# A change to a kernel

A Trainium2 kernel in Tile. Each change is traced through the code before it is run; then its result is given, and at the end why.

## The inputs

From the reference program:

~~~python
D_MODEL = 1024
BATCH = 1
SEQ = 512
DEPTH = 2
N_MIXERS = 2
N_MLSTM_LAYERS = (DEPTH + 1) // 2
N_CONV_LAYERS = DEPTH // 2
M_HEADS = 4
M_DV = D_MODEL // M_HEADS
M_DQK = M_DV // 2
M_QK_WIDTH = 2 * M_HEADS * M_DQK
M_V_WIDTH = M_HEADS * M_DV
M_IN_WIDTH = M_QK_WIDTH + M_V_WIDTH + M_V_WIDTH + 2 * M_HEADS
M_CONV_K = 4
M_CHUNK = 64
FGATE_BIAS = 3.0
C_KERNEL = 31
D_FF = 2816
F_CONV_K = 3
EPS = 1e-6
kernel_name = "hybrid_mlstm_conformer_convffn"
_first_inputs = setup_inputs
_narrow_inputs = setup_inputs
~~~

The reference program's inputs, by name, type and shape:

~~~text
x: float32 [1, 512, 1024]
norm_mix: float32 [2, 1024]
norm_ffn: float32 [2, 1024]
norm_final: float32 [1024]
m_w_in: float32 [1, 1024, 3080]
m_conv_w: float32 [1, 4, 1024]
m_conv_b: float32 [1, 1024]
m_b_gates: float32 [1, 8]
m_head_norm: float32 [1, 1024]
m_w_out: float32 [1, 1024, 1024]
c_w_in: float32 [1, 1024, 2048]
c_b_in: float32 [1, 2048]
c_dw_w: float32 [1, 31, 1024]
c_dw_b: float32 [1, 1024]
c_ln_g: float32 [1, 1024]
c_ln_b: float32 [1, 1024]
c_w_out: float32 [1, 1024, 1024]
c_b_out: float32 [1, 1024]
f_w_up: float32 [2, 1024, 5632]
f_conv_w: float32 [2, 3, 5632]
f_conv_b: float32 [2, 5632]
f_w_down: float32 [2, 2816, 1024]
~~~

## The kernel

This version passes the check below.

~~~python
import numpy as np
from contextlib import ExitStack
import concourse.bass as bass
import concourse.tile as tile
from concourse import mybir
from concourse.masks import make_identity
from concourse._compat import with_exitstack
F32 = mybir.dt.float32
F32R = mybir.dt.float32r
AF = mybir.ActivationFunctionType
ALU = mybir.AluOpType
P = 128
T = 512
D = 1024
KD = D // P
FF = 2816
NF = FF // P
NH = 4
DV = 256
NTB = T // P
CK = 31
EPS = 1e-6
QSCALE = 128.0 ** -0.5
NEG = -1.0e30
NPH = 4
NTAU = T // NPH
NJ = (CK + 2 * NPH - 3) // NPH
GR = 68
_COLS = {}
_off = 0
for _n, _w in [("norm_mix", 16), ("norm_ffn", 16), ("norm_final", 8), ("mconv_w", 32),
               ("mconv_b", 8), ("head_norm", 8), ("c_b_in", 16), ("dw_w", 8 * CK),
               ("dw_b", 8), ("ln_g", 8), ("ln_b", 8), ("c_b_out", 8),
               ("fconv_w", 2 * 44 * 3), ("fconv_b", 88), ("b_gates", 1)]:
    _COLS[_n] = _off
    _off += _w
NPAR = _off
@with_exitstack
def hybrid_trunk(ctx, tc, x_in, par_in, tph_in, wg_in, wv_in, wqk_in, wo_in, mout_in, cin_in,
                 cout_in, up_in, down_in, out):
    nc = tc.nc
    V, A, G, PE = nc.vector, nc.scalar, nc.gpsimd, nc.tensor
    const = ctx.enter_context(tc.tile_pool(name="const", bufs=1))
    wraw = ctx.enter_context(tc.tile_pool(name="wraw", bufs=4))
    wsp = ctx.enter_context(tc.tile_pool(name="wsp", bufs=3))
    work = ctx.enter_context(tc.tile_pool(name="work", bufs=1))
    psum = ctx.enter_context(tc.tile_pool(name="psum", bufs=6, space=bass.MemoryType.PSUM))
    psms = ctx.enter_context(tc.tile_pool(name="psms", bufs=2, space=bass.MemoryType.PSUM))
    uid = [0]
    def nm(s):
        uid[0] += 1
        return f"{s}_{uid[0]}"
    def bank():
        return psum.tile([P, T], F32, tag="mm", name=nm("mm"))
    def small():
        return psms.tile([P, T], F32, tag="ms", name=nm("ms"))
    par = const.tile([P, NPAR], F32, name="par")
    nc.scalar.dma_start(out=par[:, :16], in_=par_in[:, :16])
    def pcol(name, i):
        o = _COLS[name] + i
        return par[:, o : o + 1]
    xall = const.tile([P, KD, T], F32, name="xall")
    xt = [xall[:, m, :] for m in range(KD)]
    ident = const.tile([P, P], F32, name="ident")
    make_identity(nc, ident)
    ones = const.tile([P, P], F32, name="ones")
    G.memset(ones, 1.0)
    invd = const.tile([P, P], F32, name="invd")
    G.memset(invd, 1.0 / D)
    onesr = const.tile([P, P], F32R, name="onesr")
    A.copy(onesr, ones)
    invdr = const.tile([P, P], F32R, name="invdr")
    A.copy(invdr, invd)
    mhalf = const.tile([P, 4], F32, name="mhalf")
    G.memset(mhalf, -0.5)
    seq = []
    for h in range(2):
        for u in range(4):
            seq.append((wv_in[h, u], 1024))
        if h == 0:
            seq.append((wg_in, KD * 36))
    for what in "q0 o0 o1 q1 o2 o3 q2 o4 q3 o5 o6 o7".split():
        i = int(what[1])
        if what[0] == "q":
            seq += [(wqk_in[i], 1024), (wqk_in[4 + i], 1024)]
        else:
            seq.append((wo_in[i], 1024))
    for m in range(8):
        seq.append((mout_in[m], 1024))
    def ffn_units(l):
        for j in range(NF):
            seq.append((up_in[l, j], 1024))
            seq.append((up_in[l, NF + j], 1024))
        for m in range(8):
            for k0, k1 in ((0, 8), (8, 16), (16, 22)):
                seq.append((down_in[l, m, :, k0 * P : k1 * P], (k1 - k0) * P))
    ffn_units(0)
    for j in range(8):
        seq += [(cin_in[j], 1024), (cin_in[8 + j], 1024)]
    for m in range(8):
        seq.append((cout_in[m], 1024))
    ffn_units(1)
    st = {"dma": 0, "split": 0, "get": 0}
    raws, splits = {}, {}
    def feed_to(ndma, nsplit):
        while st["dma"] < min(ndma, len(seq)):
            i = st["dma"]
            ap, n = seq[i]
            r = wraw.tile([P, 1024], F32, tag="wr", name=f"wr{i}")
            nc.sync.dma_start(out=r[:, :n], in_=ap)
            raws[i] = r
            st["dma"] += 1
        while st["split"] < min(nsplit, len(seq)):
            i = st["split"]
            n = seq[i][1]
            r = raws.pop(i)
            hi = wsp.tile([P, 1024], F32R, tag="wh", name=f"wh{i}")
            lo = wsp.tile([P, 1024], F32R, tag="wl", name=f"wl{i}")
            st["last"] = A.copy(hi[:, :n], r[:, :n])
            V.tensor_tensor(out=lo[:, :n], in0=r[:, :n], in1=hi[:, :n], op=ALU.subtract)
            splits[i] = (hi, lo)
            st["split"] += 1
    def next_unit():
        i = st["get"]
        feed_to(i + 4, i + 2)
        st["get"] += 1
        return splits.pop(i)
    def mm3(ps, lh, ll, rh, rl, start, stop):
        PE.matmul(ps, lh, rh, start=start, stop=False)
        PE.matmul(ps, lh, rl, start=False, stop=False)
        PE.matmul(ps, ll, rh, start=False, stop=stop)
    xh = [None] * KD
    xl = [None] * KD
    class Norm:
        acc = None
    def norm_split(m, g):
        x = xt[m]
        xh[m] = const.tile([P, T], F32R, tag=f"xh{m}", name=nm(f"xh{m}"))
        xl[m] = const.tile([P, T], F32R, tag=f"xl{m}", name=nm(f"xl{m}"))
        A.mul(xh[m], x, g)
        V.scalar_tensor_tensor(out=xl[m], in0=x, scalar=g, in1=xh[m].bitcast(F32),
                               op0=ALU.mult, op1=ALU.subtract)
    def norm_prep(nrm, m, g):
        norm_split(m, g)
        norm_sq(nrm, m, slice(0, T))
    def norm_sq(nrm, m, c):
        if m == 0 and c.start == 0:
            nrm.acc = work.tile([P, T], F32, tag="acc", name=nm("acc"))
        if m == 0:
            A.activation(nrm.acc[:, c], xt[m][:, c], AF.Square)
            return
        sq = work.tile([P, T], F32, tag="tmp", name=nm("sq"), bufs=4)
        A.activation(sq[:, c], xt[m][:, c], AF.Square)
        e = G if m < KD - 1 else V
        e.tensor_tensor(out=nrm.acc[:, c], in0=nrm.acc[:, c], in1=sq[:, c], op=ALU.add)
    def blocks(t, c):
        return t[:, c].rearrange("p (a b) -> p a b", b=P)
    def to_rows(src, c, tag):
        nb = (c.stop - c.start) // P
        dg = work.tile([P, T], F32, tag="tmp", name=nm("dg"), bufs=4)
        V.tensor_tensor(out=blocks(dg, c), in0=src,
                        in1=ident[:].unsqueeze(1).to_broadcast([P, nb, P]), op=ALU.mult)
        r4 = work.tile([P, NTB], F32, tag=tag, name=nm(tag))
        V.tensor_reduce(out=r4[:, :nb], in_=blocks(dg, c), op=ALU.add, axis=mybir.AxisListType.X)
        return r4
    def from_rows(r4, nb, pb):
        hl = work.tile([P, 2, NTB], F32R, tag="hl", name=nm("hl"))
        V.tensor_copy(hl[:, 0, :nb], r4[:, :nb])
        V.tensor_tensor(out=hl[:, 1, :nb], in0=r4[:, :nb], in1=hl[:, 0, :nb], op=ALU.subtract)
        for i in range(2):
            dg = work.tile([P, NTB, P], F32R, tag="tmp", name=nm("dgr"), bufs=4)
            v = V.tensor_tensor(out=dg[:, :nb], in0=ident[:].unsqueeze(1).to_broadcast([P, nb, P]),
                            in1=hl[:, i, :nb].bitcast(F32).unsqueeze(2).to_broadcast([P, nb, P]),
                            op=ALU.mult)
            PE.matmul(pb, onesr, dg[:, :nb].rearrange("p a b -> p (a b)"), start=i == 0, stop=i == 1)
        return v
    def col_mean(ps, t, c, w):
        h = work.tile([P, T], F32R, tag="tmp", name=nm("ch"), bufs=4)
        l = work.tile([P, T], F32R, tag="tmp", name=nm("cl"), bufs=4)
        A.copy(h[:, c], t[:, c])
        V.tensor_tensor(out=l[:, c], in0=t[:, c], in1=h[:, c], op=ALU.subtract)
        PE.matmul(ps, w, h[:, c], start=True, stop=False)
        PE.matmul(ps, w, l[:, c], start=False, stop=True)
    def rsqrt4(r4, nb, tag):
        o4 = work.tile([P, NTB], F32, tag=tag, name=nm(tag))
        G.tensor_tensor(out=o4[:, :nb], in0=r4[:, :nb], in1=mhalf[:, :nb], op=ALU.pow)
        return o4
    def row_sums(ps, ts, c, w):
        nb = (c.stop - c.start) // P
        for i, t in enumerate(ts):
            for b in range(nb):
                s = slice(c.start + b * P, c.start + (b + 1) * P)
                PE.matmul(ps[:, 2 * b : 2 * b + 2], t[:, s], w[:, :2], start=i + b == 0,
                          stop=i == len(ts) - 1 and b == nb - 1)
    def norm_rows(nrm, c):
        n = c.stop - c.start
        ps = small()
        col_mean(ps[:, :n], nrm.acc, c, invdr)
        r4 = to_rows(ps[:, :n].rearrange("p (a b) -> p a b", b=P), c, "ms4")
        V.tensor_scalar(out=r4[:, : n // P], in0=r4[:, : n // P], scalar1=EPS, scalar2=None,
                        op0=ALU.add)
        return rsqrt4(r4, n // P, "rs4")
    hooks = []
    def run_hook():
        if hooks:
            hooks.pop(0)()
    def norm_finish(nrm):
        def first():
            rs["mid"] = norm_rows(nrm, slice(0, T))
        def second():
            rs["r4"] = rs["mid"]
            pb = small()
            from_rows(rs["r4"], NTB, pb)
            rs["b"] = work.tile([P, T], F32, tag="rsb", name=nm("rsb"))
            A.copy(rs["b"], pb)
        hooks.extend([first, second])
    rs = {}
    nrm = Norm()
    first = wraw.tile([P, 1024], F32, tag="wr", name="wr0")
    for c in range(2):
        cs = slice(c * T, c * T + T)
        nc.sync.dma_start(out=first[:, cs], in_=seq[0][0][:, cs])
        nc.sync.dma_start(out=xt[c], in_=x_in[c])
    for m in range(2, KD):
        nc.sync.dma_start(out=xt[m], in_=x_in[m])
    hi = wsp.tile([P, 1024], F32R, tag="wh", name="wh0")
    lo = wsp.tile([P, 1024], F32R, tag="wl", name="wl0")
    for c in range(2):
        cs = slice(c * T, c * T + T)
        A.copy(hi[:, cs], first[:, cs])
        V.tensor_tensor(out=lo[:, cs], in0=first[:, cs], in1=hi[:, cs], op=ALU.subtract)
        norm_split(c, pcol("norm_mix", c))
    splits[0] = (hi, lo)
    st["dma"] = st["split"] = 1
    feed_to(2, 1)
    nc.scalar.dma_start(out=par[:, 16:], in_=par_in[:, 16:])
    for m in range(2, 4):
        norm_split(m, pcol("norm_mix", m))
    feed_to(4, 2)
    for m in range(4, KD):
        norm_split(m, pcol("norm_mix", m))
    feed_to(4, 3)
    with tc.issue_after(st["last"].ins):
        for m in range(KD):
            norm_sq(nrm, m, slice(0, T))
    norm_finish(nrm)
    mctx = ExitStack()
    mp = mctx.enter_context(tc.tile_pool(name="mlstm", bufs=1))
    fm = mp.tile([P, 5 * P], F32, name="fm")
    G.memset(fm, NEG)
    G.affine_select(out=fm[:, P : 2 * P], in_=fm[:, P : 2 * P], pattern=[[1, P]], base=0,
                    channel_multiplier=-1, compare_op=ALU.not_equal, fill=0.0)
    self_ = mp.tile([GR, 2 * NH, P], F32, tag="hn", name="self", bufs=2)
    G.memset(self_, 0.0)
    for b, base in ((0, -64), (NH, -32 + NH)):
        G.affine_select(out=self_[:, b : b + NH, :], in_=self_[:, b : b + NH, :],
                        pattern=[[1, NH], [0, P]], base=64 if b == 0 else 32,
                        channel_multiplier=-1, compare_op=ALU.not_equal, fill=1.0)
    sel = mp.tile([GR, 2 * NH, P], F32R, name="sel")
    A.copy(sel, self_)
    st4 = mp.tile([GR, T], F32, name="st4")
    G.memset(st4, 0.0)
    VW = DV + 2
    vh = [mp.tile([P, NTB, VW], F32R, tag=f"vgh{h}", name=f"vh{h}") for h in range(NH)]
    vl = [mp.tile([P, NTB, VW], F32R, tag=f"vgl{h}", name=f"vl{h}") for h in range(NH)]
    for h in range(NH):
        V.memset(vh[h][:, :, DV:VW].bitcast(F32), 1.0)
        V.memset(vl[h][:, :, DV:VW].bitcast(F32), 0.0)
    def v_pair(hp):
        pv = [bank() for _ in range(NTB)]
        for u in range(4):
            wh, wl = next_unit()
            for kk in range(2):
                k = 2 * u + kk
                c = slice(kk * T, (kk + 1) * T)
                for tb in range(NTB):
                    s = slice(tb * P, (tb + 1) * P)
                    mm3(pv[tb], xh[k][:, s], xl[k][:, s], wh[:, c], wl[:, c], k == 0, k == KD - 1)
                if k >= 6:
                    run_hook()
        return pv
    def v_store(hp, pv):
        for tb in range(NTB):
            for i in range(2):
                h = 2 * hp + i
                o = vh[h][:, tb, :DV]
                src = pv[tb][:, i * DV : (i + 1) * DV]
                A.mul(o, src, rs["r4"][:, tb : tb + 1])
                V.scalar_tensor_tensor(out=vl[h][:, tb, :DV], in0=src,
                                       scalar=rs["r4"][:, tb : tb + 1], in1=o.bitcast(F32),
                                       op0=ALU.mult, op1=ALU.subtract)
    pv = v_pair(0)
    wgh, wgl = next_unit()
    pg = small()
    for k in range(KD):
        c = slice(k * 36, (k + 1) * 36)
        mm3(pg[:36, :], wgh[:, c], wgl[:, c], xh[k], xl[k], k == 0, k == KD - 1)
    v_store(0, pv)
    V.tensor_tensor(out=pg[:36, :], in0=pg[:36, :], in1=rs["b"][:36, :], op=ALU.mult)
    A.activation(st4[:36, :], pg[:36, :], AF.Identity,
                 bias=par[:36, _COLS["b_gates"] : _COLS["b_gates"] + 1])
    gt = [mp.tile([36, T], F32, tag="se", name=f"gt{i}", bufs=4)[32:36, :] for i in range(4)]
    zf, (ga, gu, gl, gr) = st4[32:36, :], gt
    V.scalar_tensor_tensor(out=ga, in0=zf, scalar=-1.0, in1=zf, op0=ALU.mult, op1=ALU.max)
    A.activation(ga, ga, AF.Exp, scale=-1.0)
    V.tensor_scalar(out=gu, in0=ga, scalar1=1.0, scalar2=None, op0=ALU.add)
    A.activation(gl, gu, AF.Ln)
    A.activation(gr, gl, AF.Exp, scale=-1.0)
    V.scalar_tensor_tensor(out=gu, in0=gu, scalar=-1.0, in1=ga, op0=ALU.add, op1=ALU.subtract)
    V.tensor_tensor(out=gu, in0=gu, in1=gr, op=ALU.mult)
    V.tensor_tensor(out=gl, in0=gl, in1=gu, op=ALU.subtract)
    lfr = mp.tile([4, T], F32, tag="cv", name="lfr", bufs=2)
    V.scalar_tensor_tensor(out=lfr, in0=zf, scalar=0.0, in1=gl, op0=ALU.min, op1=ALU.subtract)
    A.copy(st4[64:68, :], lfr)
    V.tensor_tensor_scan(st4[32:36, :], lfr, st4[0:4, :], 0.0, ALU.add, ALU.max)
    sth = mp.tile([GR, T], F32R, name="sth")
    stl = mp.tile([GR, T], F32R, name="stl")
    A.copy(sth, st4)
    V.tensor_tensor(out=stl, in0=st4, in1=sth, op=ALU.subtract)
    v_store(1, v_pair(1))
    pt = small()
    for tb in range(NTB):
        PE.transpose(pt[:, tb * GR : (tb + 1) * GR], st4[:, tb * P : (tb + 1) * P], ident[:GR, :GR])
    ptv = pt[:, : NTB * GR].rearrange("p (a b) -> p a b", a=NTB)
    li4 = mp.tile([P, NTB, NH], F32, name="li4")
    emn = mp.tile([P, NTB, NH], F32, name="emn")
    V.tensor_copy(li4, ptv[:, :, 0:4])
    A.activation(emn, ptv[:, :, 32:36], AF.Exp, scale=-1.0)
    def conv_taps(u, t, w, k):
        for s in range(1, k):
            V.scalar_tensor_tensor(out=t[:, s:], in0=u[:, : T - s], scalar=w(k - 1 - s),
                                   in1=t[:, s:], op0=ALU.mult, op1=ALU.add)
    def proj(units, ps):
        wh, wl = units
        for k in range(KD):
            c = slice(k * P, (k + 1) * P)
            mm3(ps, wh[:, c], wl[:, c], xh[k], xl[k], k == 0, k == KD - 1)
            if k == 5:
                run_hook()
    def qk_block(m):
        ps = bank()
        proj(next_unit(), ps)
        V.tensor_tensor(out=ps, in0=ps, in1=rs["b"], op=ALU.mult)
        t = mp.tile([P, T], F32, tag="cv", name=nm("cv"), bufs=2)
        A.activation(t, ps, AF.Identity, scale=pcol("mconv_w", m * 4 + 3), bias=pcol("mconv_b", m))
        conv_taps(ps, t, lambda i: pcol("mconv_w", m * 4 + i), 4)
        A.activation(t, t, AF.Silu)
        a = mp.tile([P, T], F32R, tag="qkh", name=nm("qkh"), bufs=4)
        b = mp.tile([P, T], F32R, tag="qkl", name=nm("qkl"), bufs=4)
        A.copy(a, t)
        V.tensor_tensor(out=b, in0=t, in1=a, op=ALU.subtract)
        return a, b
    sig = [None] * 8
    def o_block(m):
        ps = bank()
        proj(next_unit(), ps)
        V.tensor_tensor(out=ps, in0=ps, in1=rs["b"], op=ALU.mult)
        sig[m] = mp.tile([P, T], F32, tag="sig", name=nm("sig"), bufs=4)
        A.activation(sig[m], ps, AF.Sigmoid)
    T0 = [0, 128, 256, 256]
    def att_decay(h):
        plf, pm = small(), small()
        for p, i in ((plf, h), (pm, NH + h)):
            PE.matmul(p, sel[:, i, :], sth, start=True, stop=False)
            PE.matmul(p, sel[:, i, :], stl, start=False, stop=True)
        es = []
        for i in range(NTB):
            t0 = T0[i]
            w = T - t0
            o = P + t0 - i * P
            e = mp.tile([P, T], F32, tag="se", name=nm("se"), bufs=4)
            V.tensor_tensor_scan(e[:, :w], plf[:, t0:], fm[:, o : o + w], NEG, ALU.add, ALU.max)
            es.append((i, t0, w, e))
        for i, t0, w, e in es:
            V.scalar_tensor_tensor(out=e[:, :w], in0=e[:, :w], scalar=li4[:, i, h : h + 1],
                                   in1=pm[:, t0:], op0=ALU.add, op1=ALU.subtract)
            A.activation(e[:, :w], e[:, :w], AF.Exp)
        return es
    def att_scores(es, q, k):
        qh, ql = q
        kh, kl = k
        res = []
        for i, t0, w, e in es:
            ps = bank()
            s = slice(i * P, (i + 1) * P)
            mm3(ps[:, :w], kh[:, s], kl[:, s], qh[:, t0:], ql[:, t0:], True, True)
            V.scalar_tensor_tensor(out=e[:, :w], in0=ps[:, :w], scalar=QSCALE, in1=e[:, :w],
                                   op0=ALU.mult, op1=ALU.mult)
            a = mp.tile([P, w], F32R, tag=f"sh{i}", name=nm("sh"))
            b = mp.tile([P, w], F32R, tag=f"sl{i}", name=nm("sl"))
            A.copy(a[:, :w], e[:, :w])
            V.tensor_tensor(out=b[:, :w], in0=e[:, :w], in1=a[:, :w], op=ALU.subtract)
            res.append((a, b, t0))
        return res
    gh, gl_ = [], []
    def att_out(h, S):
        hn = mp.tile([P, NTB, DV], F32, tag="hn", name=nm("hn"), bufs=2)
        sc = mp.tile([P, 3, NTB], F32, tag="sc", name=nm("sc"), bufs=2)
        ssq, dn, rr = sc[:, 0], sc[:, 1], sc[:, 2]
        pvs = []
        for j in range(NTB):
            pv = bank()
            for i in range(j + 1):
                a, b, t0 = S[i]
                s = slice(j * P - t0, (j + 1) * P - t0)
                mm3(pv[:, :VW], a[:, s], b[:, s], vh[h][:, i, :], vl[h][:, i, :], i == 0, i == j)
            den, d1 = pv[:, DV : DV + 1], dn[:, j : j + 1]
            V.scalar_tensor_tensor(out=d1, in0=den, scalar=-1.0, in1=emn[:, j, h : h + 1],
                                   op0=ALU.mult, op1=ALU.max)
            V.tensor_tensor(out=d1, in0=den, in1=d1, op=ALU.max)
            scr = mp.tile([P, DV], F32, tag="scr", name=nm("scr"))
            A.activation(scr, pv[:, :DV], AF.Square, scale=DV ** -0.5,
                         accum_out=ssq[:, j : j + 1])
            pvs.append(pv)
        V.tensor_tensor(out=dn, in0=dn, in1=dn, op=ALU.mult)
        V.scalar_tensor_tensor(out=rr, in0=dn, scalar=EPS, in1=ssq, op0=ALU.mult, op1=ALU.add)
        rn = rsqrt4(rr, NTB, "rn")
        for j in range(NTB):
            A.mul(hn[:, j, :], pvs[j][:, :DV], rn[:, j : j + 1])
        return h, hn
    def att_close(h, hn):
        th = mp.tile([P, 2, T], F32R, tag=f"vgh{h}", name=f"gh{h}")
        tl = mp.tile([P, 2, T], F32R, tag=f"vgl{h}", name=f"gl{h}")
        for c in range(2):
            ch = 2 * h + c
            gh.append(th[:, c, :])
            gl_.append(tl[:, c, :])
            pt = bank()
            for j in range(NTB):
                PE.transpose(pt[:, j * P : (j + 1) * P], hn[:, j, c * P : (c + 1) * P], ident)
            V.scalar_tensor_tensor(out=pt, in0=pt, scalar=pcol("head_norm", ch), in1=sig[ch],
                                   op0=ALU.mult, op1=ALU.mult)
            A.copy(gh[ch], pt)
            V.tensor_tensor(out=gl_[ch], in0=pt, in1=gh[ch], op=ALU.subtract)
    def qk(h):
        return qk_block(h), qk_block(4 + h)
    E = att_decay(0)
    q = qk(0)
    o_block(0)
    o_block(1)
    S = att_scores(E, *q)
    E = att_decay(1)
    q = qk(1)
    H0 = att_out(0, S)
    o_block(2)
    o_block(3)
    S = att_scores(E, *q)
    att_close(*H0)
    E = att_decay(2)
    q = qk(2)
    H1 = att_out(1, S)
    o_block(4)
    S = att_scores(E, *q)
    att_close(*H1)
    E = att_decay(3)
    q = qk(3)
    H2 = att_out(2, S)
    o_block(5)
    S = att_scores(E, *q)
    att_close(*H2)
    o_block(6)
    H3 = att_out(3, S)
    o_block(7)
    att_close(*H3)
    def out_proj(srch, srcl, bias, g):
        nrm = Norm()
        w2 = next_unit(), next_unit()
        p2 = bank(), bank()
        for k in range(KD):
            c = slice(k * P, (k + 1) * P)
            for (wh, wl), ps in zip(w2, p2):
                mm3(ps, wh[:, c], wl[:, c], srch[k], srcl[k], k == 0, k == KD - 1)
        for m in range(8):
            if m < 2:
                ps = p2[m]
            else:
                ps = bank()
                wh, wl = next_unit()
                for k in range(KD):
                    c = slice(k * P, (k + 1) * P)
                    mm3(ps, wh[:, c], wl[:, c], srch[k], srcl[k], k == 0, k == KD - 1)
            if bias is None:
                V.tensor_tensor(out=xt[m], in0=ps, in1=xt[m], op=ALU.add)
            else:
                V.scalar_tensor_tensor(out=xt[m], in0=ps, scalar=pcol(bias, m), in1=xt[m],
                                       op0=ALU.add, op1=ALU.add)
            norm_prep(nrm, m, pcol(*g(m)))
        norm_finish(nrm)
    out_proj(gh, gl_, None, lambda m: ("norm_ffn", m))
    mctx.close()
    def ffn(l, g=None, last=False):
        fctx = ExitStack()
        fp = fctx.enter_context(tc.tile_pool(name=nm("ffn"), bufs=1))
        yh = fp.tile([P, NF, T], F32R, name=nm("yh"))
        yl = fp.tile([P, NF, T], F32R, name=nm("yl"))
        for j in range(NF):
            pa, pb = bank(), bank()
            proj(next_unit(), pa)
            proj(next_unit(), pb)
            ta = fp.tile([P, T], F32, tag="ta", name=nm("ta"), bufs=2)
            tb = fp.tile([P, T], F32, tag="tb", name=nm("tb"), bufs=2)
            both = ((pa, ta, l * 44 + j), (pb, tb, l * 44 + NF + j))
            for ps, t, m in both:
                V.tensor_tensor(out=ps, in0=ps, in1=rs["b"], op=ALU.mult)
                A.activation(t, ps, AF.Identity, scale=pcol("fconv_w", m * 3 + 2),
                             bias=pcol("fconv_b", m))
            for s in (1, 2):
                for ps, t, m in both:
                    V.scalar_tensor_tensor(out=t[:, s:], in0=ps[:, : T - s],
                                           scalar=pcol("fconv_w", m * 3 + 2 - s),
                                           in1=t[:, s:], op0=ALU.mult, op1=ALU.add)
            A.activation(ta, ta, AF.Silu)
            V.tensor_tensor(out=ta, in0=ta, in1=tb, op=ALU.mult)
            A.copy(yh[:, j, :], ta)
            V.tensor_tensor(out=yl[:, j, :], in0=ta, in1=yh[:, j, :], op=ALU.subtract)
        nrm = Norm()
        for m in range(8):
            ps = bank()
            if last and m == KD - 1:
                units = [next_unit() for _ in range(3)]
                for i in range(5, KD - 1):
                    A.mul(xt[i], xt[i], pcol("norm_final", i))
                def finish(p2, c2):
                    V.tensor_tensor(out=xt[m][:, c2], in0=p2[:, :256], in1=xt[m][:, c2], op=ALU.add)
                    sq = work.tile([P, T], F32, tag="tmp", name=nm("sq"), bufs=4)
                    A.activation(sq[:, c2], xt[m][:, c2], AF.Square)
                    A.mul(xt[m][:, c2], xt[m][:, c2], pcol("norm_final", m))
                    yield
                    pr = small()
                    row_sums(pr, (nrm.acc, sq), c2, invd)
                    r4 = work.tile([P, NTB], F32, tag="ms4", name=nm("ms4"))
                    V.tensor_scalar(out=r4[:, :2], in0=pr[:, 0:4:2], scalar1=EPS, scalar2=None,
                                    op0=ALU.add)
                    r4 = rsqrt4(r4, 2, "rs4")
                    yield
                    pb = small()
                    from_rows(r4, 2, pb[:, :256])
                    rb = work.tile([P, 256], F32, tag="rsb", name=nm("rsb"))
                    A.copy(rb, pb[:, :256])
                    for i in (0, 5, 1, 6, 2, 7, 3, 4):
                        if i >= 5:
                            G.tensor_tensor(out=xt[i][:, c2], in0=xt[i][:, c2], in1=rb, op=ALU.mult)
                        else:
                            V.scalar_tensor_tensor(out=xt[i][:, c2], in0=xt[i][:, c2],
                                                   scalar=pcol("norm_final", i), in1=pb[:, :256],
                                                   op0=ALU.mult, op1=ALU.mult)
                    for i0, i1, q in ((0, 3, nc.sync), (3, 6, nc.scalar), (6, 8, nc.sync)):
                        q.dma_start(out=out[i0:i1].rearrange("m p t -> p m t")[:, :, c2],
                                    in_=xall[:, i0:i1, c2])
                pend = iter(())
                for hf in range(2):
                    c2 = slice(hf * 256, hf * 256 + 256)
                    p2 = ps if hf == 0 else bank()
                    for k in range(NF):
                        wh, wl = units[k // 8]
                        c = slice((k % 8) * P, (k % 8 + 1) * P)
                        mm3(p2[:, :256], wh[:, c], wl[:, c], yh[:, k, c2], yl[:, k, c2],
                            k == 0, k == NF - 1)
                        if k in (3, 17):
                            next(pend, None)
                    for _ in pend:
                        pass
                    pend = finish(p2, c2)
                    next(pend)
                for _ in pend:
                    pass
                break
            for k0, k1 in ((0, 8), (8, 16), (16, 22)):
                wh, wl = next_unit()
                for k in range(k0, k1):
                    c = slice((k - k0) * P, (k - k0 + 1) * P)
                    mm3(ps, wh[:, c], wl[:, c], yh[:, k, :], yl[:, k, :], k == 0, k == NF - 1)
            V.tensor_tensor(out=xt[m], in0=ps, in1=xt[m], op=ALU.add)
            if last:
                norm_sq(nrm, m, slice(0, T))
            else:
                norm_prep(nrm, m, pcol(*g(m)))
        if not last:
            norm_finish(nrm)
        fctx.close()
    ffn(0, lambda m: ("norm_mix", 8 + m))
    cctx = ExitStack()
    cp = cctx.enter_context(tc.tile_pool(name="conv", bufs=1))
    DVE_CH, POOL_CH, PE_CH = (0, 2, 4), (1,), (3, 5, 6, 7)
    NV, NG = 5, 4
    p128 = cp.tile([P, P], F32, name="p128")
    G.memset(p128, 1.0 / P)
    pdvr = cp.tile([P, P], F32R, name="pdvr")
    A.copy(pdvr, p128)
    cacc = {c: cp.tile([P, T], F32, name=f"cacc{c}") for c in range(8)}
    tph = cp.tile([P, 8 * 4 * NJ * NPH], F32, name="tph")
    nc.sync.dma_start(out=tph, in_=tph_in)
    msk4 = cp.tile([P, P // NPH, 1], F32, name="msk4")
    V.tensor_reduce(out=msk4[:, :, 0], in_=ident.rearrange("p (a b) -> p a b", b=NPH), op=ALU.add,
                    axis=mybir.AxisListType.X)
    def glu(j, perm):
        pa, pb = bank(), bank()
        proj(next_unit(), pa)
        background(NV, NG)
        proj(next_unit(), pb)
        sg = cp.tile([P, T], F32, tag="sg", name=nm("sg"), bufs=2)
        V.tensor_tensor(out=pb, in0=pb, in1=rs["b"], op=ALU.mult)
        V.tensor_tensor(out=pa, in0=pa, in1=rs["b"], op=ALU.mult)
        A.activation(sg, pb, AF.Sigmoid, bias=pcol("c_b_in", 8 + j))
        u = cp.tile([P, T], F32, tag="u", name=nm("u"), bufs=4)
        if perm:
            V.scalar_tensor_tensor(
                out=u.rearrange("p (q t) -> p t q", q=NPH),
                in0=pa.rearrange("p (t q) -> p t q", q=NPH), scalar=pcol("c_b_in", j),
                in1=sg.rearrange("p (t q) -> p t q", q=NPH), op0=ALU.add, op1=ALU.mult)
        else:
            V.scalar_tensor_tensor(out=u, in0=pa, scalar=pcol("c_b_in", j), in1=sg, op0=ALU.add,
                                   op1=ALU.mult)
        return u
    def dw(j, i):
        return pcol("dw_w", j * CK + i)
    def conv_start(j, u):
        A.activation(cacc[j], u, AF.Identity, scale=dw(j, CK - 1), bias=pcol("dw_b", j))
    def pool_tap(j, u, s):
        p = cp.tile([P, T], F32, tag="cprod", name=nm("cprod"), bufs=2)
        A.mul(p[:, s:], u[:, : T - s], dw(j, CK - 1 - s))
        G.tensor_tensor(out=cacc[j][:, s:], in0=cacc[j][:, s:], in1=p[:, s:], op=ALU.add)
    def dve_tap(j, u, s):
        V.scalar_tensor_tensor(out=cacc[j][:, s:], in0=u[:, : T - s],
                               scalar=dw(j, CK - 1 - s), in1=cacc[j][:, s:],
                               op0=ALU.mult, op1=ALU.add)
    def toeplitz(j):
        n = 4 * NJ
        toe = cp.tile([P, 4, NJ, P], F32, tag="toe", name=nm("toe"), bufs=2)
        o = j * n * NPH
        a = tph[:, o : o + n * NPH].rearrange("p (n q) -> p n q", q=NPH)
        b = P // NPH
        for g in range(4):
            G.tensor_tensor(
                out=toe[:, g].rearrange("p n (c q) -> p n c q", q=NPH),
                in0=msk4[:].unsqueeze(1).to_broadcast([P, NJ, b, NPH]),
                in1=a[:, g * NJ : (g + 1) * NJ].unsqueeze(2).to_broadcast([P, NJ, b, NPH]),
                op=ALU.mult)
        return toe
    def shuffle(u):
        us = cp.tile([P, 4, NJ - 1 + NTAU], F32, tag="us", name=nm("us"), bufs=2)
        G.memset(us[:, :, : NJ - 1], 0.0)
        up = u.rearrange("p (q t) -> p q t", q=NPH)
        for g in range(4):
            nc.scalar.dma_start(out=us[:, g, NJ - 1 :], in_=up[32 * g : 32 * g + 32])
        return us
    def conv_pe(j, us, toe):
        back = cacc[j].rearrange("p (q t) -> p q t", q=NPH)
        for hf in range(2):
            ps = bank()
            for g in range(2):
                for i in range(NJ):
                    PE.matmul(ps[:, g * NTAU : (g + 1) * NTAU], toe[:, 2 * hf + g, i, :],
                              us[:, 2 * hf + g, NJ - 1 - i : NJ - 1 - i + NTAU],
                              start=i == 0, stop=i == NJ - 1)
            co = cp.tile([P, 2, NTAU], F32, tag="co", name=nm("co"), bufs=4)
            A.copy(co.rearrange("p g t -> p (g t)"), ps[:, : 2 * NTAU])
            for g in range(2):
                o = 32 * (2 * hf + g)
                (nc.scalar if g == 0 else nc.sync).dma_start(out=back[o : o + 32], in_=co[:, g])
    vtaps, gtaps = [], []
    def background(nv, ng):
        for q, n, f in ((vtaps, nv, dve_tap), (gtaps, ng, pool_tap)):
            for _ in range(min(n, len(q))):
                f(*q.pop(0))
    kb = cp.tile([P, T], F32, name="kb")
    s1 = cp.tile([P, T], F32, name="s1")
    s2 = cp.tile([P, T], F32, name="s2")
    d = {}
    FIRST, LAST = PE_CH[0], PE_CH[-1]
    def shift():
        d[FIRST] = cp.tile([P, T], F32, name=f"d{FIRST}")
        A.activation(d[FIRST].rearrange("p (t q) -> p t q", q=NPH),
                     cacc[FIRST].rearrange("p (q t) -> p t q", q=NPH), AF.Identity,
                     bias=pcol("dw_b", FIRST))
        pk = small()
        col_mean(pk, d[FIRST], slice(0, T), pdvr)
        A.copy(kb, pk)
        V.tensor_tensor(out=d[FIRST], in0=d[FIRST], in1=kb, op=ALU.subtract)
        G.tensor_copy(s1, d[FIRST])
        A.activation(s2, d[FIRST], AF.Square)
    def stats(j, e):
        if j in PE_CH:
            d[j] = cp.tile([P, T], F32, name=f"d{j}")
            V.scalar_tensor_tensor(
                out=d[j].rearrange("p (t q) -> p t q", q=NPH),
                in0=cacc[j].rearrange("p (q t) -> p t q", q=NPH), scalar=pcol("dw_b", j),
                in1=kb.rearrange("p (t q) -> p t q", q=NPH), op0=ALU.add, op1=ALU.subtract)
        else:
            d[j] = cacc[j]
            e.tensor_tensor(out=d[j], in0=cacc[j], in1=kb, op=ALU.subtract)
        sq = cp.tile([P, T], F32, tag="csq", name=nm("csq"), bufs=2)
        A.activation(sq, d[j], AF.Square)
        if j != LAST:
            e.tensor_tensor(out=s1, in0=s1, in1=d[j], op=ALU.add)
            e.tensor_tensor(out=s2, in0=s2, in1=sq, op=ALU.add)
        return sq
    PLAN = {
        5: [lambda: conv_pe(3, *us[3])],
        6: [shift],
        13: [lambda: stats(1, G)],
        14: [lambda: stats(0, G), lambda: stats(5, G)],
        15: [lambda: stats(2, G), lambda: stats(6, V)],
    }
    us = {}
    for j in range(8):
        u = glu(j, j in PE_CH)
        if j in PE_CH:
            us[j] = shuffle(u), toeplitz(j)
        else:
            conv_start(j, u)
            (vtaps if j in DVE_CH else gtaps).extend((j, u, s) for s in range(1, CK))
        background(NV, NG)
        for f in PLAN.get(j, ()):
            f()
    for j in PE_CH[1:]:
        background(2 * NV, 2 * NG)
        conv_pe(j, *us[j])
        for f in PLAN.get(j + 8, ()):
            f()
    background(999, 999)
    stats(4, V)
    sq = stats(LAST, V)
    pr1, pr2, pmu = small(), small(), bank()
    row_sums(pr1, (s1, d[LAST]), slice(0, T), invd)
    row_sums(pr2, (s2, sq), slice(0, T), invd)
    vm = work.tile([P, 3, NTB], F32, tag="vm", name="vm")
    V.tensor_copy(vm[:, 0], pr1[:, 0:8:2])
    V.tensor_tensor(out=vm[:, 1], in0=vm[:, 0], in1=vm[:, 0], op=ALU.mult)
    V.tensor_tensor(out=vm[:, 1], in0=pr2[:, 0:8:2], in1=vm[:, 1], op=ALU.subtract)
    v1 = V.tensor_scalar(out=vm[:, 1], in0=vm[:, 1], scalar1=0.0, scalar2=EPS, op0=ALU.max,
                         op1=ALU.add)
    from_rows(vm[:, 0], NTB, pmu)
    lr4 = rsqrt4(vm[:, 1], NTB, "rs4")
    plr = small()
    v2 = from_rows(lr4, NTB, plr)
    lrb, mub = plr, pmu
    for after, js in ((v1, (0,)), (v2, (1, 2, 3, 4, 5, 6, 7))):
        with tc.issue_after(after.ins):
            for j in js:
                V.tensor_tensor(out=d[j], in0=d[j], in1=mub, op=ALU.subtract)
    zht = cp.tile([P, KD, T], F32R, tag="toe", name="zht", bufs=2)
    zlt = cp.tile([P, KD, T], F32R, tag="toe", name="zlt", bufs=2)
    zh = [zht[:, c, :] for c in range(KD)]
    zl = [zlt[:, c, :] for c in range(KD)]
    for j in range(8):
        V.tensor_tensor(out=d[j], in0=d[j], in1=lrb, op=ALU.mult)
        A.activation(d[j], d[j], AF.Silu, scale=pcol("ln_g", j), bias=pcol("ln_b", j))
        A.copy(zh[j], d[j])
        V.tensor_tensor(out=zl[j], in0=d[j], in1=zh[j], op=ALU.subtract)
    out_proj(zh, zl, "c_b_out", lambda m: ("norm_ffn", 8 + m))
    cctx.close()
    ffn(1, last=True)
def _layout(inputs):
    f = {k: np.asarray(v) for k, v in inputs.items()}
    def ch(a):
        a = a.reshape(a.shape[:-1] + (-1, P))
        return np.moveaxis(a, -1, 0).reshape(P, -1)
    def taps(w):
        k, c = w.shape
        return w.reshape(k, c // P, P).transpose(2, 1, 0).reshape(P, -1)
    def cols(w, n=P):
        k, c = w.shape
        return w.reshape(k // P, P, c // n, n).transpose(2, 1, 0, 3).reshape(c // n, P, -1)
    bg = np.zeros((P, 1), np.float32)
    bg[0:4, 0], bg[32:36, 0] = f["m_b_gates"][0][:4], f["m_b_gates"][0][4:]
    dw = f["c_dw_w"][0].reshape(CK, KD, 4, P // 4)
    dph = np.zeros((P // NPH, NPH, KD, 4, NJ, NPH), np.float32)
    for p in range(NPH):
        for j in range(NJ):
            for q in range(NPH):
                lag = NPH * j + q - p
                if 0 <= lag < CK:
                    dph[:, p, :, :, j, q] = dw[CK - 1 - lag].transpose(2, 0, 1)
    par = np.concatenate([
        ch(f["norm_mix"]), ch(f["norm_ffn"]), ch(f["norm_final"]),
        taps(f["m_conv_w"][0]), ch(f["m_conv_b"][0]), ch(f["m_head_norm"][0]),
        ch(f["c_b_in"][0]), taps(f["c_dw_w"][0]), ch(f["c_dw_b"][0]),
        ch(f["c_ln_g"][0]), ch(f["c_ln_b"][0]), ch(f["c_b_out"][0]),
        taps(f["f_conv_w"][0]), taps(f["f_conv_w"][1]), ch(f["f_conv_b"]),
        bg,
    ], axis=1)
    w = f["m_w_in"][0]
    wv = w[:, D : 2 * D].reshape(4, 2, P, 2, T).transpose(3, 0, 2, 1, 4).reshape(2, 4, P, -1)
    wg = np.zeros((P, KD, 36), np.float32)
    wg[:, :, 0:4] = w[:, 3 * D : 3 * D + 4].reshape(KD, P, 4).transpose(1, 0, 2)
    wg[:, :, 32:36] = w[:, 3 * D + 4 :].reshape(KD, P, 4).transpose(1, 0, 2)
    wg = wg.reshape(P, -1)
    arrs = [
        f["x"][0].T.reshape(KD, P, T), par, dph.reshape(P, -1), wg, wv, cols(w[:, :D]), cols(w[:, 2 * D : 3 * D]),
        cols(f["m_w_out"][0]), cols(f["c_w_in"][0]), cols(f["c_w_out"][0]),
        np.stack([cols(f["f_w_up"][l]) for l in range(2)]),
        np.stack([cols(f["f_w_down"][l]) for l in range(2)]),
    ]
    return [np.ascontiguousarray(a) for a in arrs]
_OUTS = [((KD, P, T), "float32")]
def kernel(**inputs):
    import concourse.bacc as _bacc
    import concourse.tile as _tile
    from concourse import mybir as _mybir
    from concourse.bass_utils import run_bass_kernel_spmd as _run
    nc = _bacc.Bacc("TRN2", target_bir_lowering=False, num_devices=1)
    arrays, args = {}, []
    for i, a in enumerate(_layout(inputs)):
        arrays[f"in_{i}_dram"] = a
        args.append(nc.dram_tensor(f"in_{i}_dram", a.shape, _mybir.dt.from_np(a.dtype), kind="ExternalInput").ap())
    for i, (shape, dtype) in enumerate(_OUTS):
        dt = _mybir.dt.from_np(np.dtype(dtype))
        args.append(nc.dram_tensor(f"out_{i}_dram", shape, dt, kind="ExternalOutput").ap())
    with _tile.TileContext(nc, schedule_with_timeline_sim=True) as tc:
        hybrid_trunk(tc, *args)
    r = _run(nc, [arrays], core_ids=[0])
    o = r.results[0]["out_0_dram"]
    return np.ascontiguousarray(o.reshape(D, T).T).reshape(1, T, D)
~~~

## The check

Each version is built for the chip and then run in the instruction-level simulator with its race detector on. The run must end, and the outputs must be finite and agree with the reference within bounds. A version can fail by a data race, a semaphore race, a deadlock, NaN or inf, wrong values, a read of memory that it has not written, or a refusal by the build. The simulator fills memory that was never written with NaN and refuses most reads of bytes that still belong to an earlier tile. Tile gives a tile its slot at its first write; tiles of one tag take their slots in the order in which the code first writes them, while other ready work may be reordered; a deadlock over slots is found when the kernel is built.

## Change 1, to the kernel above

~~~diff
--- before.py
+++ after.py
@@ -582,7 +582,8 @@
     cctx = ExitStack()
     cp = cctx.enter_context(tc.tile_pool(name="conv", bufs=1))
     DVE_CH, POOL_CH, PE_CH = (0, 2, 4), (1,), (3, 5, 6, 7)
-    NV, NG = 5, 4
+    NV, NG, NG4, NPRE = 5, 4, 9, 1
+    cacc2 = cp.tile([P, T], F32, name="caccp")
     p128 = cp.tile([P, P], F32, name="p128")
     G.memset(p128, 1.0 / P)
     pdvr = cp.tile([P, P], F32R, name="pdvr")
@@ -619,7 +620,8 @@
     def pool_tap(j, u, s):
         p = cp.tile([P, T], F32, tag="cprod", name=nm("cprod"), bufs=2)
         A.mul(p[:, s:], u[:, : T - s], dw(j, CK - 1 - s))
-        G.tensor_tensor(out=cacc[j][:, s:], in0=cacc[j][:, s:], in1=p[:, s:], op=ALU.add)
+        a = cacc2 if j == 4 else cacc[j]
+        G.tensor_tensor(out=a[:, s:], in0=a[:, s:], in1=p[:, s:], op=ALU.add)
     def dve_tap(j, u, s):
         V.scalar_tensor_tensor(out=cacc[j][:, s:], in0=u[:, : T - s],
                                scalar=dw(j, CK - 1 - s), in1=cacc[j][:, s:],
@@ -688,10 +690,10 @@
                 in1=kb.rearrange("p (t q) -> p t q", q=NPH), op0=ALU.add, op1=ALU.subtract)
         else:
             d[j] = cacc[j]
-            e.tensor_tensor(out=d[j], in0=cacc[j], in1=kb, op=ALU.subtract)
+            (e or V).tensor_tensor(out=d[j], in0=cacc[j], in1=kb, op=ALU.subtract)
         sq = cp.tile([P, T], F32, tag="csq", name=nm("csq"), bufs=2)
         A.activation(sq, d[j], AF.Square)
-        if j != LAST:
+        if e is not None:
             e.tensor_tensor(out=s1, in0=s1, in1=d[j], op=ALU.add)
             e.tensor_tensor(out=s2, in0=s2, in1=sq, op=ALU.add)
         return sq
@@ -709,7 +711,13 @@
             us[j] = shuffle(u), toeplitz(j)
         else:
             conv_start(j, u)
-            (vtaps if j in DVE_CH else gtaps).extend((j, u, s) for s in range(1, CK))
+            if j == 4:
+                A.mul(cacc2[:, 1:], u[:, : T - 1], dw(j, CK - 2))
+                G.memset(cacc2[:, 0:1], 0.0)
+                for s in range(2, CK):
+                    (gtaps if s < 2 + NG4 else vtaps).append((j, u, s))
+            else:
+                (vtaps if j in DVE_CH else gtaps).extend((j, u, s) for s in range(1, CK))
         background(NV, NG)
         for f in PLAN.get(j, ()):
             f()
@@ -719,11 +727,12 @@
         for f in PLAN.get(j + 8, ()):
             f()
     background(999, 999)
-    stats(4, V)
-    sq = stats(LAST, V)
+    G.tensor_tensor(out=cacc[4], in0=cacc[4], in1=cacc2, op=ALU.add)
+    sq4 = stats(4, None)
+    sq7 = stats(LAST, None)
     pr1, pr2, pmu = small(), small(), bank()
-    row_sums(pr1, (s1, d[LAST]), slice(0, T), invd)
-    row_sums(pr2, (s2, sq), slice(0, T), invd)
+    row_sums(pr1, (s1, d[4], d[LAST]), slice(0, T), invd)
+    row_sums(pr2, (s2, sq4, sq7), slice(0, T), invd)
     vm = work.tile([P, 3, NTB], F32, tag="vm", name="vm")
     V.tensor_copy(vm[:, 0], pr1[:, 0:8:2])
     V.tensor_tensor(out=vm[:, 1], in0=vm[:, 0], in1=vm[:, 0], op=ALU.mult)
@@ -735,16 +744,16 @@
     plr = small()
     v2 = from_rows(lr4, NTB, plr)
     lrb, mub = plr, pmu
-    for after, js in ((v1, (0,)), (v2, (1, 2, 3, 4, 5, 6, 7))):
-        with tc.issue_after(after.ins):
-            for j in js:
-                V.tensor_tensor(out=d[j], in0=d[j], in1=mub, op=ALU.subtract)
     zht = cp.tile([P, KD, T], F32R, tag="toe", name="zht", bufs=2)
     zlt = cp.tile([P, KD, T], F32R, tag="toe", name="zlt", bufs=2)
     zh = [zht[:, c, :] for c in range(KD)]
     zl = [zlt[:, c, :] for c in range(KD)]
+    after = v1
     for j in range(8):
-        V.tensor_tensor(out=d[j], in0=d[j], in1=lrb, op=ALU.mult)
+        with tc.issue_after(after.ins):
+            after = V.tensor_tensor(out=d[j], in0=d[j], in1=mub, op=ALU.subtract)
+        with tc.issue_after((v2 if j < NPRE else after).ins):
+            after = V.tensor_tensor(out=d[j], in0=d[j], in1=lrb, op=ALU.mult)
         A.activation(d[j], d[j], AF.Silu, scale=pcol("ln_g", j), bias=pcol("ln_b", j))
         A.copy(zh[j], d[j])
         V.tensor_tensor(out=zl[j], in0=d[j], in1=zh[j], op=ALU.subtract)
~~~

### Trace

1. The diff, hunk by hunk.
 - Constants: `NG4 = 9`, `NPRE = 1`, and a new `cacc2`, [P, T] F32, named "caccp", in pool `cp` (bufs=1, 2 KiB per partition).
 - `pool_tap`: for j == 4 the accumulator becomes `cacc2`.
 - `stats`: `e` may be None; the subtract then runs on V, and the adds into s1, s2 are skipped. The test `j != LAST` becomes `e is not None`.
 - Main loop: j == 4 seeds `cacc2` with tap 1 by `A.mul`, zeroes column 0 by G.memset, and splits taps 2..30.
 - Tail: merge `cacc[4] += cacc2` on G, two stats without sums, `row_sums` over three tiles.
 - Normalisation: the subtract by `mub` and multiply by `lrb` are interleaved by j, with `issue_after` edges.

2. Tap coverage for channel 4. `conv_start(4, u)` writes tap 0, with weight `dw(j, CK - 1)` and the bias. The seed uses `dw(j, CK - 2)` on `u[:, : T - 1]` into columns 1..511, which equals tap s=1 with weight CK-1-1 = 29. The loop `for s in range(2, CK)` gives s = 2..10 to gtaps (9 taps, `s < 11`) and s = 11..30 to vtaps (20 taps). The sum is 1+1+9+20 = 31 = CK. Each tap occurs once.

3. Is every byte of `cacc2` written before a read? The first `pool_tap` for j=4 is s=2 and touches 2..511, written by the A.mul. The memset covers column 0; column 1 comes from the mul. The merge reads 0..511. Both writers precede in program order, and the Tile dependencies cover the Pool read after the ACT write. All bytes have a writer.

4. Do tap queues empty, and does the tag "u" (bufs=4) or "cprod" (bufs=2) deadlock? The order of u tiles is j=0..7. It is enough that u0 is free before u of j=4 is written, u1 before u5, u2 before u6 and u3 before u7. A slot is released when all accessors of the older tile finish; a reader traced later in code than the new tile's first write would cycle.
 vtaps: j=0 adds 30 taps, then background at j=0 end takes 5 (25 left). Each glu calls background once in the middle and the main loop calls it once at the end, so 10 per iteration. j=1: 15 left. j=2: mid 10 left, then +30 = 40, end 35. j=3: 25. j=4: mid 20. u4 is written after the mid call; u0's 30 taps: consumed 5+10+5 =20 by j=2 mid, 25 by its end, 30 by j=3 mid. u0 is free before u4.
 gtaps: u1 adds 30 at j=1 end, 4 taken (26). j=2: 18. j=3: 10. j=4: mid 6; then +9 = 15, end 11 (channel 1 has 2 left). j=5 mid: 4 taken, of which 2 finish channel 1, before u5's first write. u5 fits.

5. u2 for u6: after j=2 end, channel 2 has 30 left, as 5 from channel 0 were still ahead. At j=2 end the queue was 10 (channel 0) + 30, less 5 = 5 + 30. j=3 mid clears channel 0; j=3 end leaves 25. j=4 mid 20; then +20 from channel 4, end: channel 2 at 15. j=5 mid 10, end 5. j=6 mid 0, before u6's first write. As for u3 before u7, u3 is read only by `shuffle`. No cycle over "u". Channel 4's u is never displaced, as only u0..u7 exist.

6. Remaining taps. gtaps after j=4: channel 4's 9; j=5 mid takes 2, end 4, j=6 mid takes the last 3. vtaps for channel 4: 20 after j=6 mid, end 15, j=7 gives 5, and the first `background(2 * NV, ...)` finishes. `PLAN[13]` stats(1) follows all channel-1 taps; PLAN[14] stats(0), PLAN[15] stats(2) likewise.

7. Statistics sum. s1 starts with d[3]; stats 1, 0, 5, 2, 6 add with G or V. Channels 4 and 7 are passed straight to `row_sums`. Total 8 channels. Does any earlier call have changed meaning? `stats(6, V)` still adds. LAST = 7 with e=None takes the PE branch, using V explicitly, so no None dereference: fine. `(e or V)` for j=4 takes V.

8. csq has bufs=2: sq4 and sq7 are both live until the row_sums. Earlier csq tiles (stats 6, 2) have their readers traced before. Slots go 1,0,5,2,6,4,7; sq4 and sq7 occupy two distinct slots; no later csq tile exists. No stall.

9. `row_sums` with three tiles: `start=i + b == 0` is one first matmul only; `stop` at i=2, b=3. Per block columns 2b..2b+1: at b=0 the bit clear covers the bank, and other columns overwrite first, as the Trainium skill's PSUM page says of clear bits. Columns of b=1 are first hit with i=0, b=1, then accumulated. i=1, b=0 has start False. Right.

10. The merge on G: SBUF operands only, all F32, legal. The order after DVE taps on `cacc[4]` and before stats is by tile history.

11. Normalisation. For j=0: subtract after v1, multiply after v2. j=1: subtract after mult0; multiply after that subtract. The edges are on V. Could they cycle? v1 precedes from_rows(pmu), whose copies are V; v2 is the last V op of the second from_rows. sub0 needs the pmu matmuls, whose V producers are traced before and depend on nothing after. All edges run forward in program order. `lrb` and `mub` are in PSUM, in0 in SBUF: one PSUM input. Good. `after` on the last j is unused.

12. PSUM lifetimes: pmu is in tag "mm" (6 bufs), plr in "ms" (2 bufs) after pr1, pr2. plr takes pr1's slot; pr1's reader is vm's copy, traced earlier. Both remain live to j=7. `out_proj` takes banks only: p2 two plus more, beside pmu, forward only. The next small() comes in its hooks, after the loop.

13. zht moved before the subtracts in text: allocation occurs at first write. The two "toe" slots hold toeplitz(6) and toeplitz(7), whose readers, conv_pe, precede. `d[j]` stays in F32 tiles, and the sub-then-mul math per j is unchanged.

14. Space: cp grows by 2 KiB. Known cp sizes in KiB: p128 .5, pdvr .5, cacc 16, tph: NJ = (31+8-3)//4 = 9, 8·4·9·4 = 1152 floats 4.5, msk4 .125, sg 4, u 8, toe 2·18 = 36 (zht 16 fits), cprod 4, us 2·4·136·4 = 4.25, co 4·1 = 4, kb, s1, s2 6, d for 4 channels 8, csq 4: near 100. Const: par NPAR = 16+16+8+32+8+8+16+248+8+8+8+8+264+88+1 = 737 floats, 2.9; xall 16; xh/xl 32; ident, ones, invd, onesr, invdr 2.5: 53.4. wraw 16, wsp 24. work: acc 2, tmp 8, rsb 2, small: 12.2. Sum near 205.6 plus 2, so bytes are needed.

15. Bytes. cp before: 512+512+16384+4608+128+4096+8192+36864+4096+4352+4096+6144+8192+4096 = 102272. With 2048: 104320. const: 2948+16384+32768+2560+16 = 54676, with par padded to 2976 or so 54.7K. wraw 16384, wsp 3·2·4096 = 24576. work: 2048+8192+2048, plus small tags (ms4, rs4, hl, vm, each 16 to 48 bytes) of about 128 bytes, padded to 32 = 12416 or so. Sum: 104320+54720+16384+24576+12416 = 212416. The limit of about 208 KiB is about 212,800. It fits by roughly 400 bytes. The ffn pool (yh, yl 90112 + 8192 = 98304) is smaller, and cp is closed before it.

16. Forecast: no fault was found. The riskiest accesses are the new `cacc2`, closed by the A.mul and memset lines, and its 2 KiB against a thin margin, which the sum in step 15 closes. The version is expected to pass.

Verdict before the run: it passes the check (chance of passing: 85 in 100).

### Result

The version passed the check.

## Why change 1 passed

A near version deadlocked:

~~~text
DeadlockException: Deadlock detected!
Tile cacc2_4484 (needed by I-4998, InstMemset from kernel.py::716) is waiting for a slot of tag 'cacc2' (without tag= or offset=, a tile's tag is its name) of pool 'conv' (bufs=1); all of that tag's slots are held by cacc2_4491.
Tile cprod_455_5117 (needed by I-5118, InstActivation from kernel.py::622) is waiting for a slot of tag 'cprod' of pool 'conv' (bufs=2); all of that tag's slots are held by cprod_449_5059, cprod_450_5062.
Tile wh120_5728 (needed by I-5730, InstTensorCopy from kernel.py::119) is waiting for a slot of tag 'wh' of pool 'wsp' (bufs=3); all of that tag's slots are held by wh117_5325, wh118_5650, wh119_5656.
[cut]
~~~

From that version to this one:

~~~diff
--- before.py
+++ after.py
@@ -584,5 +584,5 @@
     DVE_CH, POOL_CH, PE_CH = (0, 2, 4), (1,), (3, 5, 6, 7)
     NV, NG, NG4, NPRE = 5, 4, 9, 1
-    cacc2 = cp.tile([P, T], F32, name="cacc2")
+    cacc2 = cp.tile([P, T], F32, name="caccp")
     p128 = cp.tile([P, P], F32, name="p128")
     G.memset(p128, 1.0 / P)
~~~

It could most easily have broken at the tag of the new accumulator. Tile's rule, stated in the message itself, is that without `tag=` or `offset=` a tile's tag is its name. The kernel already has `cacc = {c: cp.tile([P, T], F32, name=f"cacc{c}") for c in range(8)}`, so channel 2 owns the name `cacc2` in the same pool, `bufs=1`. This version writes `name="caccp"`, which matches none of cacc0 to cacc7 and so has its own slot.

The near version differs only there. Slots go at first write: `conv_start(2, u)` wrote channel 2's tile first, and the message shows cacc2_4491 holding the slot while the InstMemset waits for cacc2_4484. That memset is `G.memset(cacc2[:, 0:1], 0.0)` at j == 4.

Channel 2's tile cannot be released earlier, because `d[j] = cacc[j]` keeps it in use until the last reads of d[2] in the normalisation loop. Those need `mub`, hence `row_sums(pr1, (s1, d[4], d[LAST]), ...)`, hence the merge `in1=cacc2`, hence the memset. That closes the cycle. The waits on cprod and wh are likely knock-on; the message is cut.

On a chip. No chip run of this version is shown, and a pass in the simulator leaves that open.

The trace in hindsight. No step tested the deciding risk. Step 1 records the name "caccp" but never compares it with `f"cacc{c}"`, so the pass was only partly reasoned.

Step 16 says the riskiest access is "closed by the A.mul and memset lines"; those close the unwritten bytes, while the distinct name closes the slot.

Step 15 has "about 128 bytes, padded to 32": its list omits tag `rn`. The five tags ms4, rs4, hl, vm and rn pad to 32+32+32+64+32 = 192, giving work 12480, total 212480 and about 350 bytes left.

Step 4's rule that a reader traced later than the new tile's first write "would cycle" is too strong. `toeplitz(7)` needs a `toe` slot (bufs=2) that `conv_pe(5)`, traced after it, still has to read, yet the kernel before the change and this version both pass. A cycle also needs that later reader to wait for the new tile's write, directly or through other work, by data, by slots or by a fixed order, as it did by data in the near version.

Tap counts, csq slots, the eight summed channels and the `issue_after` order recount correctly. The pass settles that the pools fit and that no slot cycle remains at build.

To carry over. When a change adds an untagged tile to a pool, compare its name with every tag the pool already has, the `tag=` strings and the names of untagged tiles, including f-string names expanded over their loop, since equal tags share `bufs` slots.
